# A change to a kernel

A Trainium2 kernel in raw Bass. Each change is traced through the code before it is run; then its result is given, and at the end why.

## The inputs

From the reference program:

~~~python
D_MODEL = 1024
BATCH = 1
SEQ = 512
DEPTH = 1
GRID_W = 64
CTX_LEN = 256
SSD_HEADS = 8
SSD_HEAD_DIM = 64
SSD_INNER = SSD_HEADS * SSD_HEAD_DIM
SSD_STATE = 64
SSD_GROUPS = 2
SSD_CONV = 5
SSD_XBC = SSD_INNER + 2 * SSD_GROUPS * SSD_STATE
SSD_COLS = SSD_INNER + SSD_XBC + 2 * SSD_HEADS
HG_HEADS = 4
HG_DK = 128
HG_DV = 128
HG_INNER = HG_HEADS * HG_DV
HG_COLS = 5 * HG_INNER
D_MIX = SSD_INNER + HG_INNER
IN_COLS = SSD_COLS + HG_COLS
CHUNK = 64
N_EXPERTS = 32
TOP_K = 4
D_FF = D_MODEL
SWIGLU_ALPHA = 1.702
SWIGLU_LIMIT = 7.0
MOE_BLOCK = 128
EPS = 1e-6
kernel_name = 'hybrid_ssd_hgrn2_moe_diffusion_block'
_drawn_inputs = setup_inputs
def setup_inputs(seed: int = 0) -> dict:
    key = jax.random.key(seed)
    ks = jax.random.split(key, 26)
    f32 = jnp.float32
    nrm = lambda k, shape, s: jax.random.normal(k, shape, f32) * s
    dt0 = jnp.exp(jax.random.uniform(ks[10], (DEPTH, 2, SSD_HEADS), f32, math.log(1e-3), math.log(1e-1)))
    return {
        'x': nrm(ks[0], (BATCH, SEQ, D_MODEL), 1.0),
        'c': nrm(ks[1], (BATCH, D_MODEL), 1.0),
        'ctx': nrm(ks[2], (BATCH, CTX_LEN, D_MODEL), 1.0),
        'c_ctx': nrm(ks[3], (D_MODEL,), 1.0),
        'ada_w': nrm(ks[4], (DEPTH, D_MODEL, 6 * D_MODEL), 0.5 * D_MODEL ** -0.5),
        'ada_b': nrm(ks[5], (DEPTH, 6 * D_MODEL), 0.02),
        'mix_pre_norm': 1.0 + nrm(ks[6], (DEPTH, D_MODEL), 0.02),
        'mix_post_norm': 1.0 + nrm(ks[7], (DEPTH, D_MODEL), 0.02),
        'w_in': nrm(ks[8], (DEPTH, D_MODEL, IN_COLS), D_MODEL ** -0.5),
        'w_out': nrm(ks[9], (DEPTH, D_MIX, D_MODEL), D_MIX ** -0.5),
        'ssd_conv_w': nrm(ks[11], (DEPTH, SSD_CONV, SSD_XBC), SSD_CONV ** -0.5),
        'ssd_conv_b': nrm(ks[12], (DEPTH, SSD_XBC), 0.02),
        'ssd_dt_bias': dt0 + jnp.log(-jnp.expm1(-dt0)),
        'ssd_a_log': jnp.log(jax.random.uniform(ks[13], (DEPTH, 2, SSD_HEADS), f32, 1.0, 16.0)),
        'ssd_d': 1.0 + nrm(ks[14], (DEPTH, SSD_HEADS), 0.1),
        'ssd_norm': 1.0 + nrm(ks[15], (DEPTH, SSD_INNER), 0.02),
        'hg_lb': 1.0 + nrm(ks[16], (DEPTH + 1, 2, HG_INNER), 0.1),
        'hg_norm': 1.0 + nrm(ks[17], (DEPTH, HG_INNER), 0.02),
        'ffn_pre_norm': 1.0 + nrm(ks[18], (DEPTH, D_MODEL), 0.02),
        'ffn_post_norm': 1.0 + nrm(ks[19], (DEPTH, D_MODEL), 0.02),
        'router_w': nrm(ks[20], (DEPTH, D_MODEL, N_EXPERTS), D_MODEL ** -0.5),
        'router_b': nrm(ks[21], (DEPTH, N_EXPERTS), 0.01),
        'moe_w1': nrm(ks[22], (DEPTH, N_EXPERTS, D_MODEL, 2 * D_FF), D_MODEL ** -0.5),
        'moe_b1': nrm(ks[23], (DEPTH, N_EXPERTS, 2 * D_FF), 0.02),
        'moe_w2': nrm(ks[24], (DEPTH, N_EXPERTS, D_FF, D_MODEL), D_FF ** -0.5),
        'moe_b2': nrm(ks[25], (DEPTH, N_EXPERTS, D_MODEL), 0.02),
    }
def setup_inputs(seed=0):
    import zlib
    import numpy as np
    out = dict(_drawn_inputs(seed))
    spreads = {}
    factors = {'ctx': 5.511,
     'c_ctx': 6.275,
     'mix_pre_norm': 2.938,
     'mix_post_norm': 3.113,
     'ssd_conv_b': 3.393,
     'ssd_norm': 4.904,
     'hg_lb': 8.0,
     'hg_norm': 5.884,
     'ffn_post_norm': 25.707,
     'router_b': 4.283,
     'moe_b1': 8.0,
     'moe_b2': 8.0,
     'ssd_d': 2.751}
    for name, (base, spread) in spreads.items():
        noise = np.random.default_rng([zlib.crc32(name.encode()), seed]).standard_normal(out[name].shape)
        drawn = base * np.exp(spread * noise) if base else spread * noise
        out[name] = __import__('jax').numpy.asarray(drawn.astype(out[name].dtype))
    for name, factor in factors.items():
        out[name] = (out[name] * factor).astype(out[name].dtype)
    return out
~~~

## The kernel

This version passes the check below. Parts that the changes do not touch are left out, as marked.

~~~python
from contextlib import ExitStack
import numpy as np
import concourse.bass as bass
from concourse import mybir
F32 = mybir.dt.float32
BF16 = mybir.dt.bfloat16
U32 = mybir.dt.uint32
ALU = mybir.AluOpType
ACT = mybir.ActivationFunctionType
AX = mybir.AxisListType.X
P = 128
D = 1024
KD = D // P
SEQ, CTX = 512, 256
GRID_W = 64
ROWS = SEQ // GRID_W
NL, NCX = SEQ // P, CTX // P
NT = NL + NCX
# ... lines 19 to 22 left out
HH, HD = 4, 128
HIN = HH * HD
NE, TOPK, DFF = 32, 4, 1024
# ... lines 26 to 35 left out
CW = CONV - 4
# ... lines 37 to 40 left out
LOADS = [("ada", j) for j in range(4)] + [(n, 0) for n in ("ff", "fb", "q", "v", "xs", "bcd")] + \
# ... lines 42 to 48 left out
TAIL = [("ada", j) for j in range(4, 12)]
OUTS = [(n, t) for t in range(NL) for n in ("out0", "out1")]
UNITS = FIRST + MAIN + BACK1 + TAIL + BACK_G + BACK_Z + OUTS
NU = {u: i for i, u in enumerate(UNITS)}
# ... lines 53 to 56 left out
CC, _o = {}, 0
for _n, _w in (("c", 16), ("mpre", 8), ("fpre", 8), ("cw", 30), ("cb", 6), ("adb", 48)):
    CC[_n] = slice(_o, _o + _w)
    _o += _w
NCC = _o
# ... lines 62 to 67 left out
NSM = RR["gbias"] - RR["snorm"]
# ... lines 69 to 78 left out
    m.append(np.eye(P, dtype=bool))
# ... lines 80 to 111 left out
def program(nc, x, ctx_in, cols, rows, w_ada, w_in, w_out, w_rt, w1, w2, bb, cf_in, cu_in, rc_in, out):
    with ExitStack() as es:
        sems = {}
        def sem(n):
            if n not in sems:
                sems[n] = es.enter_context(nc.semaphore(n))
            return sems[n]
        def sb(n, shape, dt=F32):
            return es.enter_context(nc.sbuf_tensor(n, shape, dt))
        cf = sb("cf", [P, NCF])
        cu = sb("cu", [P, 7, P], U32)
        ident, le, ge, gt, lt, ones, iota = [cf[:, i * P:(i + 1) * P] for i in range(7)]
        colv = sb("colv", [P, NCC])
# ... lines 125 to 134 stand in the diff
        dts = sb("dts", [P, 5, NT, 16])
        ea = sb("ea", [P, 2, NL, HH])
        tot = sb("tot", [P, 3, NL, 16])
        eal = sb("eal", [P, 16])
        ARENA = 48152
        arena = sb("arena", [P, ARENA])
# ... lines 141 to 146 left out
        def at(o, n, pat=None, **kw):
            v = arena[:, o:o + n]
            return v.rearrange(pat, **kw) if pat else v
        HT, W0, LA0, K0, CXR0 = take(KD * 768), take(8192), take(4096), take(4096), take(6 * CW)
        QV0, S0, T0, LB0, HN0 = take(5120), take(4096), take(5632), take(2048), take(4096)
# ... lines 152 to 154 left out
        W = at(W0, 8192, "p (b k n) -> p b k n", b=2, k=KD)
        la = at(LA0, 4096, "p (d c n) -> p d c n", d=2, c=NL)
        kk = at(K0, 4096, "p (d c n) -> p d c n", d=2, c=NL)
        lac = at(CXR0, 2048, "p (d c n) -> p d c n", d=2, c=NCX)
        kc = at(CXR0 + 2048, 2048, "p (d c n) -> p d c n", d=2, c=NCX)
        cv = at(CXR0, 6 * CW, "p (m n) -> p m n", m=6)
        qT = at(QV0, 2048, "p (h t) -> p h t", h=HH)
        vv = at(QV0 + 2048, 3072, "p (c n) -> p c n", c=NT)
        HS = at(S0, 4096, "p (d c n) -> p d c n", d=2, c=NL)
        Gs = at(T0, 1024, "p (d h t) -> p d h t", d=2, h=HH)
        eG = at(T0 + 1024, 1024, "p (d h t) -> p d h t", d=2, h=HH)
        kT = at(T0 + 2048, 1024, "p (d h t) -> p d h t", d=2, h=HH)
        EE = at(T0 + 3072, 2048, "p (b w h t) -> p b w h t", b=2, w=2, h=HH)
        scr = at(T0 + 5120, 512, "p (h t) -> p h t", h=HH)
# ... lines 169 to 178 stand in the diff
        gg = at(K0, 2048, "p (c n) -> p c n", c=NL)
        SS = at(K0 + 2048, 2048, "p (d c n) -> p d c n", d=2, c=NL)
        xs = at(S0, 3072, "p (t n) -> p t n", t=NT)
        Bt = at(S0 + 3072, 768, "p (t n) -> p t n", t=NT)
        vw = at(T0, 1024, "p (b n) -> p b n", b=2)
        CB = at(T0 + 1024, 512, "p (d g t) -> p d g t", d=2, g=SG)
        ES = at(T0 + 1536, 2048, "p (d h t) -> p d h t", d=2, h=SH)
        ys = at(T0 + 3584, 1024, "p (b n) -> p b n", b=2)
        yt = at(T0 + 5120, 512)
        junk2 = at(T0 + 4608, 1024)
        mixT = at(QV0, 4096, "p (k t) -> p k t", k=KD)
        mt = at(S0, 4096, "p (c n) -> p c n", c=NL)
        x1 = at(LA0, 4096, "p (c n) -> p c n", c=NL)
# ... lines 192 to 199 stand in the diff
        M0 = 40960
        xg = at(M0, 1024)
        xgT = at(M0 + 1024, 1024, "p (k t) -> p k t", k=KD)
        xgTL = at(M0 + 1024, 512, "p (k t) -> p k t", k=KD)
        glu, lin, sg = [at(M0 + 2048 + 512 * j, 512) for j in range(3)]
        aT = at(M0 + 3584, 1024, "p (k t) -> p k t", k=KD)
        aTL = at(M0 + 3584, 512, "p (k t) -> p k t", k=KD)
        yv = at(M0 + 4608, 1024)
        bpt = at(M0 + 5632, 1536).bitcast(BF16)
        BIASH, BIASL = slice(0, 3), slice(32, 35)
# ... lines 210 to 251 left out
        ps = [pall[:, b, :] for b in range(8)]
# ... lines 253 to 256 left out
        ada_d = nc.dram_tensor("ada_d", (8, 512), F32, kind="Internal").ap()
# ... lines 258 to 262 left out
        def heads(ap, w=64):
            return ap.unsqueeze(2).to_broadcast([ap.shape[0], ap.shape[1], w])
        def chained(eng):
            n = {}
            def done(ins, s):
                ins.then_inc(sem(s), 1)
                n[s] = n.get(s, 0) + 1
                eng.wait_ge(sem(s), n[s])
            return done
        HSTEPS = [(d, s if d == 0 else NL - 1 - s) for s in range(NL - 1) for d in range(2)]
        STEPS = [(0, 0), (0, 1), (1, 0), (1, 1)] + [s for t in range(NL - 1) for s in ((0, NCX + t), (1, NT - 1 - t))]
        MIXES = [(k, c) for c in range(NL) for k in "oy"]
        slots1 = {}
        _b = BACK1 + TAIL + BACK_G
        for c in range(NL):
            for L in range(7):
                if _b:
                    slots1[c, L] = _b.pop(0)
        block = es.enter_context(nc.Block())
        @block.sync
# ... lines 283 to 330 stand in the diff
            nc.sync.dma_start(mf[:], ada_d.rearrange("a b -> (a b)")[D:3 * D].rearrange("(m p) -> p m", p=P),
                              allow_slow_non_contiguous=True).then_inc(sem("post_in"), 16)
            for h in range(2):
                nc.sync.dma_start(gw[:, h, :], ada_d.rearrange("a (q b) -> q (a b)", q=1)[:, 3 * D * h:3 * D * h + D].to_broadcast([P, D]))\
                  .then_inc(sem("post_in"), 16)
            nc.sync.dma_start(rt, w_rt.rearrange("(k p) e -> p k e", p=P)).then_inc(sem("post_in"), 16)
            o = RR["gbias"]
            nc.sync.dma_start(pst, rows[:, o:o + 4096].rearrange("a (b n) -> a b n", b=4).to_broadcast([P, 4, D]))\
              .then_inc(sem("post_in"), 16)
            nc.sync.dma_start(x1, x.rearrange("(c p) n -> p c n", p=P)).then_inc(sem("res_in"), 16)
            def load_slot(s, e):
                if s < 16:
                    h, k = s % 8 // 4, s % 4
                    src = w1[e, k * 256:(k + 1) * 256, h * 1024:(h + 1) * 1024]
                else:
                    src = w2[e, (s - 16) * 256:(s - 15) * 256, :]
                nc.sync.dma_start(wr[s], src.rearrange("a (k p) n -> p (a k) n", p=P)).then_inc(sem(f"slot_in{s}"), 16)
# ... lines 348 to 352 left out
            sp.wait_ge(sem("unit_done"), NU["z", NL - 1] + 1)
# ... lines 354 to 356 left out
            sp.wait_ge(sem("bias_stored"), 48)
            load_bias_heavy(FIRST_E)
            sp.wait_ge(sem("gw_ready"), 1)
            nc.sync.dma_start(g_d, gw[0:1, 1, :]).then_inc(sem("g_out"), 16)
            for c in range(NL):
                sp.wait_ge(sem("x1_ready"), c + 1)
                nc.sync.dma_start(x1_d[c * P:(c + 1) * P, :], x1[:, c, :]).then_inc(sem("rows_out"), 16)
                sp.wait_ge(sem("xn_ready"), c + 1)
                nc.sync.dma_start(xn_d[c * P:(c + 1) * P, :], x1n[:, c, :]).then_inc(sem("rows_out"), 16)
                if c == 1:
                    sp.wait_ge(sem("unit_done"), len(UNITS))
                    for s in (3, 4, 5, 6, 7, 16, 17, 18, 19):
                        load_slot(s, FIRST_E)
            sp.wait_ge(sem("routed"), 1)
            sp.wait_ge(sem("rows_out"), 32 * NL)
# ... lines 372 to 375 left out
            def load_w1(kind, e, i):
                for s in range(8 * kind, 8 * kind + 8):
                    if i is not None:
                        sp.wait_ge(sem(("heavy_up", "light_up")[kind]), 8 * i + s % 8 + 1)
                    load_slot(s, e)
            def load_w2(e, n):
                for s in range(16, 20):
                    sp.wait_ge(sem("down"), n + s - 15)
# ... lines 384 to 387 left out
            with sp.Fori(0, last) as i:
                el0, eh, el = [expert(2 * i + j) for j in (1, 2, 3)]
                load_w1(0, eh, i)
                sp.wait_ge(sem("bias_free"), 2 * i + 1)
# ... lines 392 to 394 left out
                sp.wait_ge(sem("bias_free"), 2 * i + 2)
# ... lines 396 to 398 left out
            sp.wait_ge(sem("heavy_up"), 8 * blocks)
            nc.sync.dma_start(fx, x1_d.rearrange("(c p) n -> p c n", p=P)).then_inc(sem("res_in"), 16)
            nc.sync.dma_start(gw2, g_d.to_broadcast([P, D])).then_inc(sem("res_in"), 16)
            sp.wait_ge(sem("all_scattered"), 1)
# ... lines 403 to 405 left out
            for c in range(NL):
                if c >= 1:
                    sp.wait_ge(sem("out_ready"), c)
                    nc.sync.dma_start(out[(c - 1) * P:c * P, :], fo[:, (c - 1) % 2]).then_inc(sem(f"out_done{(c - 1) % 2}"), 16)
            sp.wait_ge(sem("out_ready"), NL)
            nc.sync.dma_start(out[(NL - 1) * P:NL * P, :], fo[:, (NL - 1) % 2]).then_inc(sem(f"out_done{(NL - 1) % 2}"), 16)
            sp.wait_ge(sem("out_done0"), 32)
            sp.wait_ge(sem("out_done1"), 32)
        @block.tensor
        def _(pe):
            mm = nc.tensor.matmul
            tp = nc.tensor.transpose
# ... lines 418 to 426 stand in the diff
                if name == "dt":
                    for t in range(NT):
                        for k in range(KD):
                            lhs = hT[:, k, t * P:(t + 1) * P] if t < NCX else hN[:, k, (t - NCX) * P:(t - NCX + 1) * P]
                            last = mm(b[:, t * 16:(t + 1) * 16], lhs, w[:, k, 256:272],
                                      start=k == 0, stop=k == KD - 1)
# ... lines 433 to 441 stand in the diff
                    elif name == "z":
                        o, lhs, rhs = b, hN[:, k, j * P:(j + 1) * P], w[:, k, :]
                    elif name == "q":
                        o, lhs, rhs = b, w[:, k, j * P:(j + 1) * P], hT[:, k, CTX:CTX + SEQ]
                    elif name in ("xl", "bl", "cl"):
                        a = dict(x=j * P, b=0, c=P)[name[0]]
                        o, lhs, rhs = b, w[:, k, a:a + P], hN[:, k, :]
                    elif name in ("xc", "bc"):
                        a = dict(x=j * P, b=0)[name[0]]
                        o, lhs, rhs = b[:, 0:CTX], w[:, k, a:a + P], hT[:, k, 0:CTX]
                    else:
# ... lines 453 to 464 stand in the diff
                pe.wait_ge(sem("x_normed"), t + 1)
                for h in range(2):
                    n = 2 * t + h
                    if n >= 2:
                        pe.wait_ge(sem("h_read"), n - 1)
# ... lines 470 to 493 stand in the diff
            n = 0
            for d in range(2):
                for t in range(NCX):
# ... lines 497 to 505 left out
                for h in range(HH):
                    sl = slice(h * HD, (h + 1) * HD)
# ... lines 508 to 590 left out
            pe.wait_ge(sem("xs_read"), NT)
# ... lines 592 to 623 left out
            def turn_out(n):
# ... lines 625 to 628 left out
                src = osb[:, c] if k == "o" else ys[:, c % 2]
# ... lines 630 to 632 left out
            pe.wait_ge(sem("unit_read"), NU[BACK_Z[-1]] + 1)
            for c in range(NL):
# ... lines 635 to 650 left out
                for g in range(SG):
                    gs = slice(64 * g, 64 * g + 64)
# ... lines 653 to 656 left out
                    turn_out(n)
            turn_out(2 * NL - 1)
            pe.wait_ge(sem("mix_read"), 2 * NL)
# ... lines 660 to 666 stand in the diff
                pe.wait_ge(sem("xn_ready"), c + 1)
                for h in range(2):
                    n = 2 * c + h
                    if n >= 2:
                        pe.wait_ge(sem("hx_read"), n - 1)
                    for m in range(4):
                        last = tp(ps[5 + n % 2][:, m * P:(m + 1) * P], x1n[:, c, (4 * h + m) * P:(4 * h + m + 1) * P], ident)
                    last.then_inc(sem("hx_turned"), 1)
                pe.wait_ge(sem("hx_read"), 2 * (c + 1))
                for k in range(KD):
                    last = mm(ps[3][:, c * NE:(c + 1) * NE], hxT[:, c % 2, k, :], rt[:, k, :], start=k == 0, stop=k == KD - 1)
# ... lines 678 to 707 left out
            pe.sem_inc(sem("act_turned"), 1)
# ... lines 709 to 828 left out
                    down_light(s)
        @block.scalar
        def _(act):
# ... lines 832 to 851 stand in the diff
                elif name == "q":
                    i = A(qT[:, j, :], b, ACT.Silu)
                elif name == "v":
                    i = A(vv[:, j, :], b, ACT.Copy)
                elif name in ("xl", "bl", "cl", "xc", "bc"):
                    m = dict(x=j, b=4, c=5)[name[0]]
                    if m >= 2:
                        act.wait_ge(sem("conv_done"), m - 1)
                    else:
                        act.wait_ge(sem("raw_zeroed"), 1)
                    i = A(raw[:, m % 2, 2:2 + SEQ], b, ACT.Copy) if name[1] == "l" else \
                        A(raw[:, m % 2, 6 + SEQ:6 + SEQ + CTX], b[:, 0:CTX], ACT.Copy)
                elif name == "dt":
                    i = A(dts[:, 0].rearrange("p t n -> p (t n)"), b[:, 0:NT * 16], ACT.Copy)
                elif name == "g":
                    i = A(gg[:, j, :], b, ACT.Silu)
                elif name == "z":
                    i = A(zz[:, j, :], b, ACT.Silu)
                else:
# ... lines 871 to 880 stand in the diff
                    act.wait_ge(sem("h_read"), n + 1)
                    to = hT[:, 4 * h:4 * h + 4, CTX:CTX + SEQ].rearrange("p k (g r) -> p k r g", r=ROWS)
                    src = ps[5 + n % 2].rearrange("p (k r g) -> p k r g", k=4, r=2)
                    for r in range(2):
                        last = A(to[:, :, 2 * c + r, :], src[:, :, r, :], ACT.Copy)
                    last.then_inc(sem("hp_read"), 1)
            square_x(0)
            square_x(1)
            for t in range(NCX, NT):
# ... lines 890 to 915 stand in the diff
                    act.wait_ge(sem("hkw"), n - 1)
                act.wait_ge(sem("hd_done"), n + 1)
                A(tk[:, n % 2, :], ps[3], ACT.Exp).then_inc(sem("hd_exp"), 1)
                n += 1
            for m, (d, c) in enumerate(HSTEPS):
                act.wait_ge(sem("hkw"), min(n - 1, 2 * NCX))
# ... lines 922 to 929 left out
            def sums(c):
                if c:
                    act.wait_ge(sem("e_sub"), 7 * c)
                for d in range(2):
                    act.wait_ge(sem("g_done"), 2 * c + d + 1)
                    A(Gs[:, d].rearrange("p h t -> p (h t)"), ps[3 + d], ACT.Copy).then_inc(sem("g_copied"), 1)
# ... lines 936 to 941 left out
            for c in range(NL):
                for d in range(2):
                    A(eG[:, d].rearrange("p h t -> p (h t)"), ps[3 + d], ACT.Exp).then_inc(sem("g_read"), 1)
                for L in range(8):
# ... lines 946 to 949 left out
                    if c == 2 and L < 6:
                        act.wait_ge(sem("conv_done"), L + 1)
                        A(cv[:, L], cv[:, L], ACT.Silu).then_inc(sem("cv_ready"), 1)
# ... lines 953 to 961 left out
                A(osb[:, c, :], ps[7], ACT.Copy).then_inc(sem("ho_read"), 1)
            act.wait_ge(sem("sdec_done"), 1)
            for d in range(2):
                A(t3[:, :, 8 * d:8 * d + 8], ps[7][:, 48 * d:48 * d + 48].rearrange("p (t n) -> p t n", n=8), ACT.Exp)
                src = ps[7][:, 256 + 32 * d:288 + 32 * d].rearrange("p (c n) -> p c n", n=8)
# ... lines 967 to 971 left out
            for c in range(NL + 1):
# ... lines 973 to 978 left out
                if c:
# ... lines 980 to 982 left out
                    A(ss[:, 2, 3 + c:4 + c], ss[:, 1, 3 + c:4 + c], ACT.Sqrt).then_inc(sem("y_rt"), 1)
                if c < NL:
                    if c:
                        act.wait_ge(sem("mix_ready"), 2 * c - 1)
                    for h in range(HH):
                        sl = slice(h * HD, (h + 1) * HD)
                        done(A(junk2[:, sl], osb[:, c, sl], ACT.Square, accum_out=ss[:, 0, h:h + 1]), "o_sq")
                    act.wait_ge(sem("o_ms"), c + 1)
                    A(ss[:, 2, 0:HH], ss[:, 1, 0:HH], ACT.Sqrt).then_inc(sem("o_rt"), 1)
            outs = list(OUTS)
            read(outs.pop(0))
            read(outs.pop(0))
            for c in range(NL):
                for j, (s, src) in enumerate((("m", mt), ("n", x1))):
                    if s == "m":
                        act.wait_ge(sem("unit_read"), NU["out1", c] + 1)
# ... lines 999 to 1005 stand in the diff
                        read(outs.pop(0))
            act.wait_ge(sem("route_step"), 2)
            A(xrank, ps[1][0:NE, :], ACT.Copy).then_inc(sem("route_kept"), 1)
            act.wait_ge(sem("route_step"), 4)
            A(kmt, ps[4][0:NE, :], ACT.Copy).then_inc(sem("route_kept"), 1)
# ... lines 1011 to 1014 left out
            act.sem_inc(sem("y_ready"), 1)
# ... lines 1016 to 1025 left out
            def gate_heavy(n):
                act.wait_ge(sem("glu_ready"), n)
                A(sg, glu, ACT.Sigmoid, scale=ALPHA).then_inc(sem("sg_ready"), 1)
            def gate_light(n):
                act.wait_ge(sem("glu_ready"), n)
                A(sg[:, 0:256], glu[:, 0:256], ACT.Sigmoid, scale=ALPHA).then_inc(sem("sg_ready"), 1)
            def keep_heavy(hf, n):
                act.wait_ge(sem("act_turned"), n + 1)
                A(aT[:, 4 * hf:4 * hf + 4, :].rearrange("p k t -> p (k t)"), ps[6 + hf], ACT.Copy).then_inc(sem("aT_ready"), 1)
            def keep_light(hf, n):
                act.wait_ge(sem("act_turned"), n + 1)
                A(aTL[:, 4 * hf:4 * hf + 4, :].rearrange("p (g j) t -> p g j t", g=2),
                  ps[6 + hf][:, 0:256].rearrange("p (j g t) -> p g j t", j=2, g=2), ACT.Copy).then_inc(sem("aT_ready"), 1)
# ... lines 1039 to 1041 left out
            with act.Fori(0, blocks) as i:
# ... lines 1043 to 1049 left out
                A(yv, pall[:, 4:6, :].rearrange("p b n -> p (b n)"), ACT.Copy).then_inc(sem("y_ready"), 1)
# ... lines 1051 to 1057 left out
                spread_heavy(1)
                act.wait_ge(sem("down"), 8 * i + 8)
                act.wait_ge(sem("heavy_moved"), i + 2)
                A(yv[:, 0:512], ps[4], ACT.Copy).then_inc(sem("y_ready"), 1)
# ... lines 1062 to 1068 stand in the diff
            tt, ts, stt, cp = nc.vector.tensor_tensor, nc.vector.tensor_scalar, nc.vector.scalar_tensor_tensor, nc.vector.tensor_copy
            done = chained(v)
            def mean(s, col, width, count):
                v.wait_ge(sem(f"{s}_sq"), count * (col.stop - col.start if s == "o" else 1))
# ... lines 1073 to 1087 stand in the diff
                    ks = slice(4 * h, 4 * h + 4)
                    to = hT[:, ks, t * P:(t + 1) * P] if t < NCX else hN[:, ks, (t - NCX) * P:(t - NCX + 1) * P]
                    done(cp(to, ps[5 + (2 * t + h) % 2].rearrange("p (k t) -> p k t", k=4)), "h_read")
            for t in range(NT + 1):
                if t < NT:
# ... lines 1093 to 1131 stand in the diff
                    v.wait_ge(sem("hd_exp"), n + 1)
                    done(tt(kc[:, d, t], kc[:, d, t], tk[:, n % 2], ALU.mult), "hkw")
                    n += 1
                v.wait_ge(sem("hctx_done"), d + 1)
                done(cp(HS[:, d, d * (NL - 1)], ps[4 + d]), "hctx_read")
            for m, (d, c) in enumerate(HSTEPS):
# ... lines 1138 to 1142 left out
                for h in range(HH):
                    sl = slice(h * HD, (h + 1) * HD)
                    last = stt(HS[:, d, c + 1 - 2 * d, sl], HS[:, d, c, sl], ea[:, d, c, h:h + 1], ps[4][:, sl], ALU.mult, ALU.add)
# ... lines 1146 to 1156 left out
            for c in range(NL):
# ... lines 1158 to 1161 left out
                def subtract(L, lv):
# ... lines 1163 to 1174 left out
                    tt(kr, mb, gbr, ALU.subtract).then_inc(sem("e_sub"), 1)
# ... lines 1176 to 1184 left out
                def keep(L, lv):
                    v.wait_ge(sem("level_done"), lv + 1)
                    src = ps[5 + lv % 2].rearrange("p (h t) -> p h t", h=HH)
# ... lines 1188 to 1199 left out
                for L in range(8):
# ... lines 1201 to 1215 left out
                    if (c, L - 1) in slots1 and slots1[c, L - 1] in ready:
                        v.wait_ge(sem("unit_read"), NU[slots1[c, L - 1]] + 1)
# ... lines 1218 to 1220 left out
                if c == 1:
                    v.wait_ge(sem("unit_read"), NU["dt", 0] + 1)
# ... lines 1223 to 1247 left out
            for n, (d, t) in enumerate(STEPS):
# ... lines 1249 to 1255 left out
                else:
                    c = t - NCX
                    to = SS[:, d, c + 1 - 2 * d, :]
# ... lines 1259 to 1264 left out
            def finish_y(c):
# ... lines 1266 to 1268 left out
                v.wait_ge(sem("unit_read"), NU["z", c] + 1)
# ... lines 1270 to 1272 left out
            def finish_o(c):
# ... lines 1274 to 1278 left out
                v.wait_ge(sem("unit_read"), NU["g", c] + 1)
# ... lines 1280 to 1290 left out
            for c in range(NL + 1):
# ... lines 1292 to 1318 left out
                if c < NL:
# ... lines 1320 to 1324 left out
                    for g in range(SG):
                        for d in range(2):
                            o = slice(256 * g, 256 * g + 256)
                            a = 8 * d + 4 * g
                            last = tt(split((y, yt)[d][:, o]), split(ps[7 if g == 0 else 3][:, 256 * d:256 * d + 256]),
                                      heads(tot[:, 2, c, a:a + 4]), ALU.mult)
                    done(last, "v_chain")
                    done(tt(y, y, yt, ALU.add), "v_chain")
                    done(tt(y, y, ps[6], ALU.add), "sy_read")
# ... lines 1334 to 1340 stand in the diff
            done(stt(Af[:], mf[:, 8:16], 1.0, colv[:, CC["fpre"]], ALU.add, ALU.mult), "v_chain")
            v.wait_ge(sem("rc_in"), 16)
            for to, src in ((identb, ident), (leb, le), (onesb, ones), (offH, rcv["offh"]), (offL, rcv["offl"])):
                cp(to, src)
            for to, src in ((rselH, rcv["heavy"]), (rselL, rcv["light"])):
                last = cp(to.rearrange("p c w -> p (c w)"), src)
# ... lines 1347 to 1356 stand in the diff
                    for m in range(4):
                        k = 4 * h + m
                        last = ts(hxT[:, c % 2, k, :], ps[5 + (2 * c + h) % 2][:, m * P:(m + 1) * P], Af[:, k:k + 1],
                                  mf[:, k:k + 1], ALU.mult, ALU.add)
# ... lines 1361 to 1365 left out
                done(cp(topf[:, c], topi[:, c]), "v_chain")
                for k in range(TOPK):
                    last = ts(OH[:, c, k], iota[:, 0:NE], topf[:, c, k:k + 1], None, ALU.is_equal)
# ... lines 1369 to 1378 left out
            done(nc.vector.tensor_reduce(order, cmp, AX, ALU.add), "v_chain")
# ... lines 1380 to 1422 left out
            def swiglu(b, w, n):
# ... lines 1424 to 1426 left out
                ts(g3, u[:, :, :, 0], LIMIT, None, ALU.min).then_inc(sem("glu_ready"), 1)
                ts(l3, u[:, :, :, 1], LIMIT, -LIMIT, ALU.min, ALU.max).then_inc(sem("u_read"), 1)
                v.wait_ge(sem("glu_ready"), n)
                v.wait_ge(sem("u_read"), n)
                stt(l3, l3, 1.0, g3, ALU.add, ALU.mult).then_inc(sem("lin_ready"), 1)
# ... lines 1432 to 1439 left out
            done(nc.vector.tensor_reduce(gsum[:].rearrange("p c a -> p (c a)"), gate[:], AX, ALU.add), "v_chain")
            done(nc.vector.reciprocal(gsum[:], gsum[:]), "v_chain")
            done(tt(gate[:], gate[:], gsum[:].to_broadcast([P, NL, TOPK]), ALU.mult), "v_chain")
            with v.Fori(0, blocks) as i:
                v.wait_ge(sem("heavy_moved"), i + 1)
                v.wait_ge(sem("idx_ready"), 2 * i + 1)
                cp(spH[:], ixH[:, 1:2]).then_inc(sem("sp_ready"), 1)
# ... lines 1447 to 1455 left out
                cp(spL[:], ixL[:, 1:2]).then_inc(sem("sp_ready"), 1)
# ... lines 1457 to 1463 left out
            for c in range(NL):
                v.wait_ge(sem(f"fin_in{c}"), 16)
                if c >= 2:
                    v.wait_ge(sem(f"out_done{c % 2}"), 16)
                o = fo[:, c % 2]
# ... lines 1469 to 1475 stand in the diff
        @block.gpsimd
        def _(pool):
            pool.wait_ge(sem("routed"), 1)
            blocks = pool.value_load(cnt_u[0:1, 0:1], min_val=PAIRS, max_val=NIT - 1)
            pool.sem_inc(sem("heavy_moved"), 1)
            pool.sem_inc(sem("light_moved"), 1)
# ... lines 1482 to 1491 left out
            with pool.Fori(0, blocks) as i:
                pool.wait_ge(sem("idx_ready"), 2 * i + 3)
                pool.wait_ge(sem("xg_turned"), 3 * i + 3)
                pool.sem_inc(sem("moving"), 1)
# ... lines 1496 to 1498 left out
                pool.sem_inc(sem("moving"), 1)
# ... lines 1500 to 1502 left out
                pool.sem_inc(sem("heavy_moved"), 1)
                pool.wait_ge(sem("idx_ready"), 2 * i + 4)
                pool.wait_ge(sem("xg_turned"), 3 * i + 5)
                pool.sem_inc(sem("moving"), 1)
# ... lines 1507 to 1509 left out
                pool.sem_inc(sem("moving"), 1)
# ... lines 1511 to 1513 left out
                pool.sem_inc(sem("light_moved"), 1)
            pool.sem_inc(sem("all_scattered"), 1)
def kernel(x, c, ctx, c_ctx, ada_w, ada_b, mix_pre_norm, mix_post_norm, w_in, w_out, ssd_conv_w, ssd_conv_b, ssd_dt_bias,
# ... lines 1517 to 1528 left out
    rows = np.concatenate([np.asarray(a).reshape(-1) for a in (
# ... lines 1530 to 1532 left out
    cf, cu = consts()
    arrays = dict(x=np.asarray(x)[0], ctx_in=np.asarray(ctx)[0], cols=cols, rows=np.ascontiguousarray(rows),
                  w_ada=np.asarray(ada_w)[0], w_in=np.asarray(w_in)[0], w_out=np.asarray(w_out)[0],
# ... lines 1536 to 1543 left out
~~~

## The check

Each version is built for the chip and then run in the instruction-level simulator with its race detector on. The run must end, and the outputs must be finite and agree with the reference within bounds. A version can fail by a data race, a semaphore race, a deadlock, NaN or inf, wrong values, a read of memory that it has not written, or a refusal by the build. The simulator fills memory that was never written with NaN and refuses most reads of bytes that still belong to an earlier tile.

## Change 1, to the kernel above

~~~diff
--- before.py
+++ after.py
@@ -125,10 +125,10 @@
         rowv = sb("rowv", [P, NSM])
         row = {n: rowv[:, RR[n] - RR["snorm"]:RR[n] - RR["snorm"] + w] for n, w in
                (("snorm", 512), ("hnorm", 512), ("dtb", 16), ("alog", 16), ("dsk", 8), ("rb", 32))}
-        sc = sb("sc", [P, KD, 2])
+        sc = sb("sc", [P, KD, 32])
         mcol = sb("mcol", [P, 16, 2])
         mf = sb("mf", [P, 16])
-        arow2 = sb("arow2", [1, 512])
+        arow = sb("arow", [P, 512])
         Am = sb("Am", [P, KD, 2])
         Af = sb("Af", [P, KD])
         ss = sb("ss", [P, 3, 8])
@@ -169,10 +169,11 @@
         raw = at(LB0, 2 * CONV, "p (b n) -> p b n", b=2)
         lbr = at(LB0, 1024, "p (d n) -> p d n", d=2)
         oml = at(LB0 + 1024, 1024, "p (d n) -> p d n", d=2)
-        xt = at(S0, 2048, "p (b n) -> p b n", b=2)
-        junk = at(T0 + 3072, 1024)
-        lbraw = at(T0, 2048)
-        arow = at(T0 + 4096, 1024, "p (b n) -> p b n", b=2)[0:2]
+        xt = at(S0, 6144, "p (b n) -> p b n", b=NT)
+        junk = at(T0 + 4096, 1024)
+        lbraw = at(T0 + 2048, 2048)
+        adaw = at(LA0, 16384, "p (l k n) -> p l k n", l=4, k=2)
+        Wk = at(W0, 8192, "p (b k n) -> p b k n", b=2, k=2)
         tk = at(T0, 1024, "p (b n) -> p b n", b=2)
         osb = la[:, 0]
         zz = at(LA0 + 2048, 2048, "p (c n) -> p c n", c=NL)
@@ -192,8 +193,8 @@
         pst = at(K0, 4096, "p (a n) -> p a n", a=4)
         x1n = at(K0, 4096, "p (c n) -> p c n", c=NL)
         hxT = at(T0, 2048, "p (b k t) -> p b k t", b=2, k=KD)
-        bsrc = at(LA0, 3072)
-        bparts = at(K0, 4608).bitcast(BF16).rearrange("p (r n) -> p r n", r=3)
+        bsrc = at(S0, 3072)
+        bparts = at(T0, 4608).bitcast(BF16).rearrange("p (r n) -> p r n", r=3)
         WSLOT = [2048 * s for s in range(7)] + [CXR0] + [14336 + 2048 * s for s in range(4)] + [32768 + 2048 * s for s in range(4)] + \
                 [24576 + 2048 * s for s in range(4)]
         wr = [at(o, 2048, "p (k n) -> p k n", k=2) for o in WSLOT]
@@ -283,48 +284,46 @@
         def _(sp):
             nc.sync.dma_start(cf[:], cf_in).then_inc(sem("consts_in"), 16)
             nc.sync.dma_start(colv[:], cols).then_inc(sem("consts_in"), 16)
-            def load_x(t):
-                if t >= 2:
-                    sp.wait_ge(sem("x_turned"), 2 * (t - 1))
-                src = ctx_in[t * P:(t + 1) * P, :] if t < NCX else x[(t - NCX) * P:(t - NCX + 1) * P, :]
-                nc.sync.dma_start(xt[:, t % 2, :], src).then_inc(sem(f"x_in{t % 2}"), 16)
+            def load_x(b):
+                src = ctx_in if b == 0 else x[(b - 1) * 2 * P:b * 2 * P, :]
+                nc.sync.dma_start(xt[:, 2 * b:2 * b + 2, :], src.rearrange("(b p) n -> p b n", p=P)).then_inc(sem(f"x_in{b}"), 16)
             def load(i):
                 name, j = LOADS[i]
-                if i >= 2:
+                if i >= 6:
                     sp.wait_ge(sem("unit_done"), LAST[LOADS[i - 2]] + 1)
                 if name == "ada":
-                    src = w_ada[:, j * 512:(j + 1) * 512]
+                    b, l = j // 4, j % 4
+                    src = w_ada[256 * l:256 * l + 256, 2048 * b:2048 * b + 2048]
+                    to = adaw[:, l] if b == 0 else Wk[:, i % 2]
                 elif name == "out":
                     src = w_out[:, j * 512:(j + 1) * 512]
+                    to = W[:, i % 2]
                 else:
                     src = w_in[:, COL[name][0]:COL[name][0] + COL[name][1]]
-                nc.sync.dma_start(W[:, i % 2, :, 0:src.shape[1]],
-                                  src.rearrange("(k p) n -> p k n", p=P)).then_inc(sem(f"w_in{i % 2}"), 16)
-                if i >= 2 and LOADS[i - 2] in TAIL:
-                    p = LOADS[i - 2][1] - 4
+                    to = W[:, i % 2, :, 0:src.shape[1]]
+                nc.sync.dma_start(to, src.rearrange("(k p) n -> p k n", p=P)).then_inc(sem(f"ada_in{i}" if i < 4 else f"w_in{i % 2}"), 16)
+                if i >= 2 and LOADS[i - 2] in (("ada", 7), ("ada", 11)):
+                    b = LOADS[i - 2][1] // 4 - 1
                     sp.wait_ge(sem("unit_read"), NU[LOADS[i - 2]] + 1)
-                    nc.sync.dma_start(ada_d[p:p + 1, :], arow2[:]).then_inc(sem("ada_out"), 16)
-            load_x(0)
-            load_x(1)
-            load(0)
-            load_x(2)
-            load_x(3)
-            load(1)
-            load_x(4)
-            load_x(5)
+                    for g in range(4):
+                        nc.sync.dma_start(ada_d[4 * b + g:4 * b + g + 1, :], arow[32 * g:32 * g + 1, :]).then_inc(sem("ada_out"), 16)
+            for b in range(NT // 2):
+                load_x(b)
+            for i in range(4):
+                load(i)
             o = RR["snorm"]
+            load(4)
+            sp.wait_ge(sem("x_turned"), 2 * NT)
+            nc.sync.dma_start(lbraw, rows[:, 0:2048].to_broadcast([P, 2048])).then_inc(sem("rows_in"), 16)
             nc.sync.dma_start(bsrc[0:NE, :], bb).then_inc(sem("bias_src"), 16)
-            nc.sync.dma_start(lbraw, rows[:, 0:2048].to_broadcast([P, 2048])).then_inc(sem("rows_in"), 16)
-            load(2)
-            load(3)
-            nc.sync.dma_start(cu[:], cu_in.rearrange("p (m t) -> p m t", m=7)).then_inc(sem("rows_in"), 16)
-            nc.sync.dma_start(rowv[:], rows[:, o:o + NSM].to_broadcast([P, NSM])).then_inc(sem("rows_in"), 16)
-            load(4)
             load(5)
+            nc.sync.dma_start(cu[:], cu_in.rearrange("p (m t) -> p m t", m=7)).then_inc(sem("post_in"), 16)
+            nc.sync.dma_start(rowv[:], rows[:, o:o + NSM].to_broadcast([P, NSM])).then_inc(sem("post_in"), 16)
+            load(6)
             sp.wait_ge(sem("bias_split"), 5)
             for r in range(3):
                 nc.sync.dma_start(bp_d[r], bparts[0:NE, r, :]).then_inc(sem("bias_stored"), 16)
-            for i in range(6, len(LOADS)):
+            for i in range(7, len(LOADS)):
                 load(i)
             sp.wait_ge(sem("mix_read"), 2 * NL)
             sp.wait_ge(sem("ada_out"), 16 * len(TAIL))
@@ -418,9 +417,22 @@
             def unit(u):
                 name, j = u
                 i = AT[group(u)]
-                pe.wait_ge(sem(f"w_in{i % 2}"), 16 * (i // 2 + 1))
-                if NU[u] >= 3:
+                if i < 4:
+                    pe.wait_ge(sem(f"ada_in{i}"), 16)
+                else:
+                    pe.wait_ge(sem(f"w_in{i % 2}"), 16 * (i // 2 - 1))
+                if NU[u] >= 3 and not (name == "ada" and j % 4):
                     pe.wait_ge(sem("unit_read"), NU[u] - 2)
+                if name == "ada":
+                    l = j % 4
+                    b = ps[NU["ada", j - l] % 3]
+                    w = adaw[:, l] if j < 4 else Wk[:, i % 2]
+                    for k in range(2):
+                        for g in range(4):
+                            last = mm(b[32 * g:32 * g + 32, :], sc[:, 2 * l + k, :], w[:, k, g * 512:(g + 1) * 512],
+                                      start=2 * l + k == 0, stop=2 * l + k == KD - 1)
+                    last.then_inc(sem("unit_done"), 1)
+                    return
                 if u == ("xl", 0):
                     pe.wait_ge(sem("hn_mod"), 1)
                 w, b = W[:, i % 2], ps[NU[u] % 3]
@@ -433,9 +445,9 @@
                     last.then_inc(sem("unit_done"), 1)
                     return
                 for k in range(KD):
-                    if name == "ada":
-                        o, lhs, rhs = b[0:2, :], sc[:, k, :], w[:, k, :]
-                    elif name in ("ff", "fb", "v", "g"):
+                    if u == ("ff", 0):
+                        pe.wait_ge(sem("h_mod"), k + 1)
+                    if name in ("ff", "fb", "v", "g"):
                         a = CTX + j * P if j < NL else (j - NL) * P
                         lhs = hT[:, k, a:a + P]
                         o, rhs = b, w[:, k, :]
@@ -453,12 +465,10 @@
                         o, lhs, rhs = b, mixT[:, k, j * P:(j + 1) * P], w[:, k, :]
                     last = mm(o, lhs, rhs, start=k == 0, stop=k == KD - 1)
                 last.then_inc(sem("unit_done"), 1)
-            def ada_turn(j):
-                pe.wait_ge(sem("unit_read"), NU["ada", j] + 1)
-                if j:
-                    pe.wait_ge(sem("arow_read"), j)
+            def ada_turn():
+                pe.wait_ge(sem("unit_read"), 4)
                 for m in range(4):
-                    last = tp(ps[3][:, 2 * m:2 * m + 2], arow[0:2, j % 2, m * P:(m + 1) * P], ident[0:2, 0:2])
+                    last = tp(ps[3][:, m * P:(m + 1) * P], arow[:, m * P:(m + 1) * P], ident)
                 last.then_inc(sem("arow_turned"), 1)
             pe.wait_ge(sem("consts_in"), 32)
             def turn_x(t):
@@ -470,24 +480,14 @@
                     if n - 2 >= 2 * NCX:
                         pe.wait_ge(sem("hp_read"), n - 1 - 2 * NCX)
                     for m in range(4):
-                        last = tp(ps[5 + n % 2][:, m * P:(m + 1) * P], xt[:, t % 2, (4 * h + m) * P:(4 * h + m + 1) * P], ident)
+                        last = tp(ps[5 + n % 2][:, m * P:(m + 1) * P], xt[:, t, (4 * h + m) * P:(4 * h + m + 1) * P], ident)
                     last.then_inc(sem("x_turned"), 1)
-            turn_x(0)
-            turn_x(1)
+            for t in range(NT):
+                turn_x(t)
             pe.wait_ge(sem("sc_ready"), 1)
-            unit(("ada", 0))
-            turn_x(2)
-            turn_x(3)
-            unit(("ada", 1))
-            ada_turn(0)
-            turn_x(4)
-            turn_x(5)
-            unit(("ada", 2))
-            ada_turn(1)
-            unit(("ada", 3))
-            ada_turn(2)
-            ada_turn(3)
-            pe.wait_ge(sem("h_mod"), 1)
+            for l in range(4):
+                unit(("ada", l))
+            ada_turn()
             for u in MAIN:
                 unit(u)
             pe.wait_ge(sem("la_ready"), 2)
@@ -660,7 +660,7 @@
             outs = list(OUTS)
             for _ in range(4):
                 unit(outs.pop(0))
-            pe.wait_ge(sem("post_in"), 80)
+            pe.wait_ge(sem("post_in"), 112)
             for c in range(NL):
                 for _ in range(min(2, len(outs))):
                     unit(outs.pop(0))
@@ -832,20 +832,23 @@
             A = nc.scalar.activation
             done = chained(act)
             act.wait_ge(sem("consts_in"), 32)
-            A(sc[:].rearrange("p k s -> p (k s)"), colv[:, CC["c"]], ACT.Silu).then_inc(sem("sc_ready"), 1)
+            act.wait_ge(sem("mod_ready"), 1)
+            A(sc[:, :, 0:2], colv[:, CC["c"]].rearrange("p (k s) -> p k s", s=2), ACT.Silu).then_inc(sem("sc_ready"), 1)
             def read(u):
                 name, j = u
                 act.wait_ge(sem("unit_done"), NU[u] + 1)
                 b = ps[NU[u] % 3]
                 if name == "ada":
-                    if j >= 4:
-                        if j > 4:
-                            act.wait_ge(sem("ada_out"), 16 * (j - 4))
-                        i = A(arow2[:], b[0:1, :], ACT.Copy)
-                    else:
-                        if j >= 2:
-                            act.wait_ge(sem("arow_turned"), j - 1)
-                        i = A(arow[:, j % 2, :], b[0:2, :], ACT.Copy)
+                    if j % 4 != 3:
+                        if NU[u]:
+                            act.wait_ge(sem("unit_read"), NU[u])
+                        act.sem_inc(sem("unit_read"), 1)
+                        return
+                    if j > 3:
+                        act.wait_ge(sem("arow_turned"), 1)
+                    if j > 7:
+                        act.wait_ge(sem("ada_out"), 16 * 4)
+                    i = A(arow[:], ps[NU["ada", j - 3] % 3], ACT.Copy)
                 elif name in ("ff", "fb"):
                     d = int(name == "fb")
                     i = A(kk[:, d, j, :] if j < NL else kc[:, d, j - NL, :], b, ACT.Sigmoid)
@@ -871,10 +874,10 @@
                     i = A(mt[:, j, (name == "out1") * 512:(name == "out1") * 512 + 512], b, ACT.Copy)
                 i.then_inc(sem("unit_read"), 1)
             def square_x(t):
-                act.wait_ge(sem(f"x_in{t % 2}"), 16 * (t // 2 + 1))
-                done(A(junk, xt[:, t % 2, :], ACT.Square, accum_out=ss[:, 0, t:t + 1]), "x_sq")
-                act.wait_ge(sem("x_ms"), t + 1)
-                A(ss[:, 2, t:t + 1], ss[:, 1, t:t + 1], ACT.Sqrt).then_inc(sem("x_rt"), 1)
+                act.wait_ge(sem(f"x_in{t // 2}"), 16)
+                done(A(junk, xt[:, t, :], ACT.Square, accum_out=ss[:, 0, t:t + 1]), "r_sq")
+                act.wait_ge(sem("r_ms"), t + 1)
+                A(ss[:, 2, t:t + 1], ss[:, 1, t:t + 1], ACT.Sqrt).then_inc(sem("r_rt"), 1)
             def order_x(t):
                 for h in range(2):
                     n, c = 2 * t + h, t - NCX
@@ -890,26 +893,22 @@
                 square_x(t)
                 if t > NCX:
                     order_x(t - 1)
-                if t == 3:
-                    read(("ada", 0))
-                if t == 5:
-                    read(("ada", 1))
             order_x(NT - 1)
-            read(("ada", 2))
-            read(("ada", 3))
-            act.wait_ge(sem("lb_diff"), 1)
-            A(lbr.rearrange("p d n -> p (d n)"), lbraw[:, 0:1024], ACT.Sigmoid).then_inc(sem("sc_ready"), 1)
-            act.wait_ge(sem("am_ready"), 1)
+            for l in range(4):
+                read(("ada", l))
+            act.wait_ge(sem("mod_ready"), 2)
             act.wait_ge(sem("h_read"), 2 * NT)
             for k in range(KD):
                 last = A(hN[:, k, :], hN[:, k, :], ACT.Identity, bias=mcol[:, k, 0:1], scale=Am[:, k, 0:1])
             last.then_inc(sem("hn_mod"), 1)
-            act.wait_ge(sem("bias_stored"), 48)
+            act.wait_ge(sem("mod_ready"), 3)
+            A(lbr.rearrange("p d n -> p (d n)"), lbraw[:, 0:1024], ACT.Sigmoid).then_inc(sem("sc_ready"), 1)
             for u in MAIN:
                 read(u)
             act.wait_ge(sem("f_ready"), 2 * NT)
             A(at(LA0, 4096), at(LA0, 4096), ACT.Ln).then_inc(sem("la_ready"), 1)
             A(at(CXR0, 2048), at(CXR0, 2048), ACT.Ln).then_inc(sem("la_ready"), 1)
+            act.wait_ge(sem("bias_stored"), 48)
             n = 0
             for _ in range(2 * NCX):
                 if n >= 2:
@@ -999,7 +998,7 @@
                     if s == "n":
                         act.wait_ge(sem("x1_ready"), c + 1)
                     done(A(junk2, src[:, c, :], ACT.Square, accum_out=ss[:, 0, c:c + 1]), "r_sq")
-                    act.wait_ge(sem("r_ms"), 2 * c + j + 1)
+                    act.wait_ge(sem("r_ms"), NT + 2 * c + j + 1)
                     A(ss[:, 2, c:c + 1], ss[:, 1, c:c + 1], ACT.Sqrt).then_inc(sem("r_rt"), 1)
                     if s == "m" and outs:
                         read(outs.pop(0))
@@ -1062,7 +1061,7 @@
             for c in range(NL):
                 act.wait_ge(sem("f_sum"), c + 1)
                 done(A(junk2, fo[:, c % 2], ACT.Square, accum_out=ss[:, 0, c:c + 1]), "r_sq")
-                act.wait_ge(sem("r_ms"), 2 * NL + c + 1)
+                act.wait_ge(sem("r_ms"), NT + 2 * NL + c + 1)
                 A(ss[:, 2, c:c + 1], ss[:, 1, c:c + 1], ACT.Sqrt).then_inc(sem("r_rt"), 1)
         @block.vector
         def _(v):
@@ -1073,15 +1072,11 @@
                 done(ts(ss[:, 1, col], ss[:, 0, col], 1.0 / width, EPS, ALU.mult, ALU.add), f"{s}_ms")
                 v.wait_ge(sem(f"{s}_rt"), count)
                 done(nc.vector.reciprocal(ss[:, 1, col], ss[:, 2, col]), "v_chain")
+            done(v.memset(sc[:], 0.0), "mod_ready")
             v.memset(ones3[:], 1.0)
-            def modulation(j):
-                v.wait_ge(sem("arow_turned"), j + 1)
-                s = slice(4 * j, 4 * j + 4)
-                adb = colv[:, CC["adb"]][:, s]
-                done(tt(mcol[:, s, :], ps[3][:, 0:8].rearrange("p (m s) -> p m s", s=2), heads(adb, 2), ALU.add), "arow_read")
             def norm_x(t):
-                mean("x", slice(t, t + 1), D, t + 1)
-                done(ts(xt[:, t % 2, :], xt[:, t % 2, :], ss[:, 1, t:t + 1], None, ALU.mult), "x_normed")
+                mean("r", slice(t, t + 1), D, t + 1)
+                done(ts(xt[:, t, :], xt[:, t, :], ss[:, 1, t:t + 1], None, ALU.mult), "x_normed")
             def store_x(t):
                 for h in range(2):
                     v.wait_ge(sem("x_turned"), 2 * t + h + 1)
@@ -1093,39 +1088,44 @@
                     norm_x(t)
                 if t:
                     store_x(t - 1)
-            v.wait_ge(sem("bias_src"), 16)
-            b = bsrc[0:NE, :]
-            for r in range(3):
-                done(cp(bparts[0:NE, r, :], b), "bias_split")
-                if r < 2:
-                    done(tt(b, b, bparts[0:NE, r, :], ALU.subtract), "bias_split")
-            v.wait_ge(sem("rows_in"), 48)
-            done(tt(lbraw[:, 0:1024], lbraw[:, 0:1024], lbraw[:, 1024:2048], ALU.subtract), "lb_diff")
-            for j in range(4):
-                modulation(j)
+            v.wait_ge(sem("arow_turned"), 1)
+            done(tt(mcol[:].rearrange("p (g m) s -> p g m s", g=4),
+                    ps[3].rearrange("p (m g z) -> p g m z", m=4, g=4)[:, :, :, 0:2],
+                    colv[:, CC["adb"]][:, 0:16].rearrange("p (g m) -> p g m", g=4).unsqueeze(3).to_broadcast([P, 4, 4, 2]), ALU.add), "v_chain")
             v.wait_ge(sem("consts_in"), 32)
-            done(stt(Am[:], mcol[:, 8:16, :], 1.0, heads(colv[:, CC["mpre"]], 2), ALU.add, ALU.mult), "am_ready")
+            done(stt(Am[:], mcol[:, 8:16, :], 1.0, heads(colv[:, CC["mpre"]], 2), ALU.add, ALU.mult), "mod_ready")
             v.wait_ge(sem("hp_read"), 2 * NL)
             for k in range(KD):
                 for s, o in ((1, hT[:, k, 0:CTX]), (0, hT[:, k, CTX:CTX + SEQ])):
                     last = ts(o, o, Am[:, k, s:s + 1], mcol[:, k, s:s + 1], ALU.mult, ALU.add)
-            last.then_inc(sem("h_mod"), 1)
+                last.then_inc(sem("h_mod"), 1)
+            v.wait_ge(sem("rows_in"), 16)
+            done(tt(lbraw[:, 0:1024], lbraw[:, 0:1024], lbraw[:, 1024:2048], ALU.subtract), "mod_ready")
             v.wait_ge(sem("sc_ready"), 2)
             done(ts(oml, lbr, -1.0, 1.0, ALU.mult, ALU.add), "v_chain")
+            def split_bias(n):
+                b, r = bsrc[0:NE, :], n // 2
+                if n == 0:
+                    v.wait_ge(sem("bias_src"), 16)
+                if n % 2 == 0:
+                    done(cp(bparts[0:NE, r, :], b), "bias_split")
+                else:
+                    done(tt(b, b, bparts[0:NE, r, :], ALU.subtract), "bias_split")
             for u in MAIN:
                 if u[0] in ("ff", "fb"):
                     d, j = int(u[0] == "fb"), u[1]
                     v.wait_ge(sem("unit_read"), NU[u] + 1)
-                    if j == 0:
-                        v.wait_ge(sem("bias_stored"), 48)
                     kd, ld = (kk[:, d, j], la[:, d, j]) if j < NL else (kc[:, d, j - NL], lac[:, d, j - NL])
                     done(tt(ld, kd, oml[:, d], ALU.mult), "v_chain")
                     done(tt(ld, ld, lbr[:, d], ALU.add), "v_chain")
                     done(ts(kd, ld, -1.0, 1.0, ALU.mult, ALU.add), "f_ready")
+                    if d == 0 and j < 5:
+                        split_bias(j)
                 elif u[0] == "q":
                     v.wait_ge(sem("unit_read"), NU[u] + 1)
                     done(ts(qT[:, u[1]], qT[:, u[1]], HD ** -0.5, None, ALU.mult), "v_chain")
             done(v.memset(raw, 0.0), "raw_zeroed")
+            v.wait_ge(sem("post_in"), 32)
             n = 0
             for d in range(2):
                 for t in range(NCX):
@@ -1334,7 +1334,7 @@
                     for n in range(max(2 * c - 1, 0), 2 * c + 1):
                         store_out(n)
             store_out(2 * NL - 1)
-            v.wait_ge(sem("post_in"), 80)
+            v.wait_ge(sem("post_in"), 112)
             done(tt(gw, gw, pst[:, 0:2], ALU.add), "v_chain")
             done(tt(gw, gw, pst[:, 2:4], ALU.mult), "gw_ready")
             done(tt(mf[:], mf[:], colv[:, CC["adb"]][:, 24:40], ALU.add), "v_chain")
@@ -1347,10 +1347,10 @@
             done(last, "v_chain")
             v.wait_ge(sem("res_in"), 16)
             for c in range(NL):
-                mean("r", slice(c, c + 1), D, 2 * c + 1)
+                mean("r", slice(c, c + 1), D, NT + 2 * c + 1)
                 done(stt(mt[:, c], mt[:, c], ss[:, 1, c:c + 1], gw[:, 0], ALU.mult, ALU.mult), "v_chain")
                 done(tt(x1[:, c], x1[:, c], mt[:, c], ALU.add), "x1_ready")
-                mean("r", slice(c, c + 1), D, 2 * c + 2)
+                mean("r", slice(c, c + 1), D, NT + 2 * c + 2)
                 done(ts(x1n[:, c], x1[:, c], ss[:, 1, c:c + 1], None, ALU.mult), "xn_ready")
                 for h in range(2):
                     v.wait_ge(sem("hx_turned"), 2 * c + h + 1)
@@ -1469,7 +1469,7 @@
                 done(ts(o, fin[c][:, 0], gate[:, c, 0:1], None, ALU.mult), "v_chain")
                 for k in range(1, TOPK):
                     done(stt(o, fin[c][:, k], gate[:, c, k:k + 1], o, ALU.mult, ALU.add), "f_sum" if k == TOPK - 1 else "v_chain")
-                mean("r", slice(c, c + 1), D, 2 * NL + c + 1)
+                mean("r", slice(c, c + 1), D, NT + 2 * NL + c + 1)
                 v.wait_ge(sem("res_in"), 48)
                 done(stt(o, o, ss[:, 1, c:c + 1], gw2, ALU.mult, ALU.mult), "v_chain")
                 done(tt(o, o, fx[:, c], ALU.add), "out_ready")
~~~

### Trace

1. Hunks in order.
- `sc` grows to `[P, KD, 32]`; `arow` becomes a whole `[P, 512]` tensor.
- `xt` holds six tiles; `junk` and `lbraw` move; `adaw` and `Wk` are new views; `bsrc` and `bparts` go to S0 and T0.
- sync: x comes in three loads, ada in 256-row slices; semaphores `x_in{b}`, `ada_in{i}`; `cu` and `rowv` count on `post_in`; `ada_out` comes in two groups of four.
- PE: ada units accumulate four column groups in one bank; `ada_turn` makes four 128-wide transposes into `ps[3]`; `h_mod` is waited per k; `post_in` is 112.
- ACT: `sc` waits `mod_ready`; ada reads mostly only count; `x_*` becomes `r_*`; the `bias_stored` wait moves.
- DVE: memset of `sc`, one `mcol` instruction, `h_mod` per k, bias splitting inside MAIN, NT added to the `r` counts.

2. Arena. HT 0, W0 6144, LA0 14336, K0 18432, CXR0 22528. `raw[..., 6+SEQ:6+SEQ+CTX]` plus two suggests CONV 776, so CW is 772. That gives QV0 27160, S0 32280, T0 36376, LB0 42008 and HN0 44056, ending at 48152, the value of `ARENA`. `adaw` is 14336..30720, below S0. `xt` is 32280..38424, `lbraw` 38424..40472, `junk` 40472..41496: disjoint.

3. Does `bparts` (36376..40984) destroy `lbraw` early? DVE waits `sc_ready` 2, the sigmoid's completion, before `split_bias`. `bsrc` is loaded after `x_turned` 12, when PE has finished with `xt`. ACT first writes `tk` at T0 after `bias_stored` 48. Those overlaps are ordered.

4. Can x processing stall with all turns first? PE `turn_x(5)`, n=10, waits `h_read` 9 and `hp_read` 5. ACT's `order_x(4)` gives 5 and 6 after `square_x(5)`, which needs DVE's `norm_x(5)`. DVE reaches that after `store_x(3)`, already fed by `turn_x(3)`. For n=6 PE needs `hp_read` 1, from `order_x(2)` at ACT's t=3. The initial `mod_ready` 1 comes from DVE's first instruction. No cycle.

5. Loads. Units 0 to 3 wait `ada_in{i}` 16. Load 4 gives `w_in0` 16, matching `16 * (4 // 2 - 1)`; load 5 gives `w_in1` 16; load 6 gives 32 after ff is done. The `bias_split` 5 wait needs ff j=0..4 only, whose weights are load 4. Load 7 waits for fb, already loaded. The queue advances.

6. PSUM for ada: units 0..3 all use `ps[0]`. Each group writes partitions 32g..32g+31, and start is set once per quadrant, at l=0, k=0. The Trainium skill's PSUM page says clearing is per bank and quadrant, so the four open groups stay separate. ff 0 (unit 4) uses `ps[1]`, unit 5 `ps[2]`, and unit 6 returns to `ps[0]` after `unit_read` 4, the copy of ada 3.
With TAIL starting at unit a, bank a%3 serves a..a+3 and (a+1)%3 serves a+4..a+7. Unit a+9 waits for a+7 reads and unit a+10 for a+8. Both reuses are covered.

7. Are ACT's bare increments ordered? `act.wait_ge(sem("unit_read"), NU[u])` precedes `sem_inc`, so an earlier activation's increment has arrived. Tail `arow`: j=7 waits `arow_turned` 1; j=11 waits `ada_out` 64, the first group's four DMAs. The next group's DMAs wait for the ada 11 read, so they cannot supply that count. Total is 8 times 16 = 128, equal to `16 * len(TAIL)`.

8. Counts: `r_ms` on ACT is NT+2c+j+1 and on DVE NT+2c+1 and NT+2c+2, the final ones NT+2·NL+c+1; six x rounds precede, so they agree. `post_in` is 80+32=112. DVE's wait of 32 can only be met by `cu` and `rowv`, since the other five wait for `mix_read`. Hidden readers of `rowv` are not printed. `mod_ready` goes 1, 2, 3 from DVE alone.

9. Operands: each slice reads rows 256l+128k+p, matched by `sc[:, 2*l+k, :]`. The memset zeros columns 2..31, so every `ps[0]` row is defined, and ACT overwrites columns 0:2 after `mod_ready` 1. Growth of `sc` is 960 bytes; hidden tensors prevent a total.

10. The layout into `mcol`. Quadrant g holds ada columns g*512..g*512+511. PE writes `ps[3][:, m*P:(m+1)*P]` from `arow[:, m*P:(m+1)*P]`, so `ps[3][p, 128m+32g+s]` is ada column 512g+128m+p for stream s. Block 4g+m belongs in `mcol[:, 4g+m, s]`.
The source is `rearrange("p (m g z) -> p m g z", m=4, g=4)[:, :, :, 0:2]`, with m as its second dimension and g as its third. The output is `"p (g m) s -> p g m s"`, with g second and m third. Both are [128, 4, 4, 2], so no shape test objects.

11. Does another line undo the swap? By hand, output (0,1,s) is `mcol` block 1. Source (0,1,s) is column 0+32+s, that is m=0, g=1: ada block 4. Bias block 1 is added, because `adb` is viewed "(g m)". Output (0,2) takes block 8, a scale block, as a shift. Output (2,0), scale block 8, takes m=2, g=0: block 2, a shift. Only blocks 0, 5, 10 and 15 come right. `Am` reads `mcol[:, 8:16, :]` and both modulations read `mcol[:, k, s:s+1]` directly in natural channel order. Nothing permutes back.

12. Size: `ada_w` has spread 0.5·D^-0.5, so shifts and scales are some tenths for x and larger for the context, whose `c_ctx` is multiplied by 6.275. Twelve of sixteen blocks are exchanged, half of those twelve or more crossing between shift and scale, so the h feeding every projection is wrong by far more than rounding. Routing follows from x1 and can change also. All data remain finite.

13. Weighing: the waits, banks and overlaps traced close. The permuted modulation is certain on every schedule, with nothing earlier found to stop the run. The forecast is a completed run with finite outputs outside the bound; residual doubt is the unprinted SBUF total and hidden readers.

Verdict before the run: it gives wrong values (chance of passing: 4 in 100).

### Result

The version passed the check. It also gave the right result on a Trainium2 chip.

## Why change 1 passed

A near version failed with a semaphore race:

~~~text
SemaphoreRace: PE (I-605) waits for semaphore $104 w_in0 >= 16, which can be met by SP (I-57) (incremented it to 16) and also by SP (I-61) (incremented it to 32): on hardware the wait may pass after either.
~~~

From that version to this one (the hunks that bear on the fault; 6 others are left out):

~~~diff
--- before.py
+++ after.py
@@ -302,5 +302,5 @@
                     src = w_in[:, COL[name][0]:COL[name][0] + COL[name][1]]
                     to = W[:, i % 2, :, 0:src.shape[1]]
-                nc.sync.dma_start(to, src.rearrange("(k p) n -> p k n", p=P)).then_inc(sem(f"ada_in{i}" if i in (2, 3) else f"w_in{i % 2}"), 16)
+                nc.sync.dma_start(to, src.rearrange("(k p) n -> p k n", p=P)).then_inc(sem(f"ada_in{i}" if i < 4 else f"w_in{i % 2}"), 16)
                 if i >= 2 and LOADS[i - 2] in (("ada", 7), ("ada", 11)):
                     b = LOADS[i - 2][1] // 4 - 1
@@ -418,8 +418,8 @@
                 name, j = u
                 i = AT[group(u)]
-                if i in (2, 3):
+                if i < 4:
                     pe.wait_ge(sem(f"ada_in{i}"), 16)
                 else:
-                    pe.wait_ge(sem(f"w_in{i % 2}"), 16 * max(i // 2, 1))
+                    pe.wait_ge(sem(f"w_in{i % 2}"), 16 * (i // 2 - 1))
                 if NU[u] >= 3 and not (name == "ada" and j % 4):
                     pe.wait_ge(sem("unit_read"), NU[u] - 2)
~~~

The easiest place to break is the load semaphore. The near version put load 0 and load 4 both on `w_in0`. In `load(i)` the unit wait applies only from `if i >= 6:`, so loads 0 to 4 are issued with nothing holding load 4 back until ada unit 0 is done. PE's `w_in0 >= 16` is ada unit 0's, since in the near version load 4's units wait for `16 * max(4 // 2, 1)`, which is 32. It could then be met by `I-57` (to 16) or `I-61` (to 32). Those ids are four apart, as loads 0 and 4 are. That message supplies the rule: a wait must not be meetable by an increment that it does not count, unless that increment is ordered after the wait or after the increments that it counts. The Trainium skill's DMA page also warns that two DMAs in flight on one semaphore can fill each other's count.

This version gives loads 0 to 3 their own `ada_in{i}`. Load 4 is the first on `w_in0` (16, and `16 * (4 // 2 - 1)` is 16). Load 6 raises it to 32 only after waiting for `unit_done` of load 4's last unit, so PE has passed. Load 5 and load 7 on `w_in1` do the same.

The modulation is also right: the transpose puts ada column 512g+128m+p at `ps[3]` column 128m+32g+s, and the view delivers it as g, then m, into `mcol` block 4g+m.

The trace in hindsight. Steps 10 and 11 went wrong. The placement of column 128m+32g+s was correct, but the `ps[3]` source was quoted as "p (m g z) -> p m g z". The add needs, and the passing result bears out, the order "p (m g z) -> p g m z", the same g, m order as `mcol` and `adb`. The equal shapes [128, 4, 4, 2] were taken as hiding a swap, and the quoted string was not read again against the diff. Output (0,1,s) then takes column 128+s, which is m=1, g=0, ada block 1, with bias block 1; output (2,0) takes column 64+s, scale block 8. No block is exchanged. Step 12's size estimate and step 13's certainty rested on the false swap and fall with it. Step 5 recounted `w_in0` correctly but did not ask whether load 0 and load 4 could be in flight together, the question that the near version's run answers.

To carry over. When more loads are issued ahead of their consumers, check that none of them raises a semaphore read by a wait that does not count it, unless it is ordered after that wait or after the increments that the wait counts. Before claiming a layout swap, recopy the view string and run one off-diagonal block through it.
